# A change to a kernel

A Trainium2 kernel in raw Bass. Each change is traced through the code before it is run; then its result is given, and at the end why.

## The inputs

From the reference program:

~~~python
D_MODEL = 2048
BATCH = 1
SEQ = 256
DEPTH = 2
CHUNK = 64
EXPAND = 2
D_INNER = EXPAND * D_MODEL
HEAD_DIM = 128
N_HEADS = D_INNER // HEAD_DIM
N_LEFT_CHUNKS = 8
BAND = (N_LEFT_CHUNKS + 1) * CHUNK
REL_CLIP = 256
N_REL = 2 * REL_CLIP + 1
Q_BLOCK = 128
N_A_LAYERS = DEPTH // 2
N_B_LAYERS = DEPTH - N_A_LAYERS
EPS = 1e-6
NEG_INF = -1e30
N_META = 16
D_MIX = D_MODEL
CONV_W = D_MIX // 4
CONV_K = 31
HEAD_DIM_2 = 64
N_HEADS_2 = (D_MIX // 2) // HEAD_DIM_2
N_KV = 4
GROUP = N_HEADS_2 // N_KV
ATT_W = N_HEADS_2 * HEAD_DIM_2
KV_W = N_KV * HEAD_DIM_2
WINDOW = 128
BLOCK = 128
ROT_DIM = HEAD_DIM_2 // 4
ROPE_THETA = 500000.0
LRU_W = D_MIX // 4
LRU_HEADS = 8
LRU_HEAD_DIM = LRU_W // LRU_HEADS
LRU_CONV_K = 4
LRU_C = 8.0
IN_WIDTHS = (CONV_W, CONV_W, CONV_W,
             ATT_W, KV_W, KV_W, ATT_W,
             LRU_W, LRU_W)
IN_TOTAL = sum(IN_WIDTHS)
OUT_IN = CONV_W + ATT_W + LRU_W
LN_EPS = 1e-5
DEEPNORM_ALPHA = (2.0 * DEPTH) ** 0.25
NEG_INF_2 = -1e30
def setup_inputs(seed=0):
    out = dict(first_inputs(seed))
    for name, value in second_inputs(seed + 1).items():
        if name != "x":
            out[name + "_2"] = value
    return out
def setup_inputs(seed=0):
    import zlib
    import numpy as np
    out = dict(_drawn_inputs(seed))
    spreads = {}
    factors = {'a_norm': 8.0,
     'a_rel_bias': 8.0,
     'kv_norm': 8.0,
     'f_w': 2.912,
     'b_norm': 8.0,
     'final_norm': 2.888,
     'ln_in_g_2': 2.863,
     'conv_dw_b_2': 8.0,
     'conv_ln_g_2': 52.633,
     'conv_ln_b_2': 52.553,
     'conv_pw_b_2': 38.531,
     'attn_sinks_2': 48.367,
     'lru_conv_b_2': 8.0,
     'lru_ba_2': 200.0,
     'lru_bx_2': 64.0,
     'ln_in_b_2': 4.008}
    for name, (base, spread) in spreads.items():
        noise = np.random.default_rng([zlib.crc32(name.encode()), seed]).standard_normal(out[name].shape)
        drawn = base * np.exp(spread * noise) if base else spread * noise
        out[name] = __import__('jax').numpy.asarray(drawn.astype(out[name].dtype))
    for name, factor in factors.items():
        out[name] = (out[name] * factor).astype(out[name].dtype)
    return out
~~~

## The kernel

This version passes the check below. Parts that the changes do not touch are left out, as marked.

~~~python
from contextlib import ExitStack
import concourse.bass as bass
from concourse import mybir
import itertools
import numpy as np
F32 = mybir.dt.float32
F32R = mybir.dt.float32r
ALU = mybir.AluOpType
ACT = mybir.ActivationFunctionType
AX_X = mybir.AxisListType.X
P = 128
D = 2048
KT = D // P
S = 256
# ... lines 15 to 20 left out
PIECES = 4
# ... lines 22 to 33 left out
UNIT0 = {"A": 0, "B": UNITS_ATT + UNITS_OUT}
OUTPUT0 = {"A": 0, "B": UNITS_ATT + OUT_N}
# ... lines 36 to 42 left out
CT = 4
# ... lines 44 to 119 left out
        self.engine, self.sem, self.base, self.done = engine, sem, 0, 0
# ... lines 121 to 126 left out
VECTORS = ["a_norm", "b_norm", "kv_norm", "final_norm", "ln_in_g_2", "ln_in_b_2"]
def part_of(w, s, shape):
    return w[:, s, 0:1, :] if shape == "tile" else w[:, s, :, 0:P]
def build_program(nc, io, const_at):
    with ExitStack() as ctx:
# ... lines 132 to 143 left out
        proj = ctx.enter_context(nc.psum_tensor("proj", [P, 4, 512], F32))
        ps_s = ctx.enter_context(nc.psum_tensor("ps_s", [P, 2, 512], F32))
        ps_t = ctx.enter_context(nc.psum_tensor("ps_t", [P, 2, 512], F32))
        cum_dram = nc.dram_tensor("cumulative_log_forget", (HEADS, S), F32).ap()
        ident, ones = consts[:, 0:P], consts[:, P:2 * P]
        x1 = x_res[:, :, META:T]
# ... lines 150 to 153 left out
        h_kv, h_q = gated[:, 0:KT], gated[:, KT:2 * KT]
# ... lines 155 to 168 left out
        masks = {"A": one.take(384), "B": one.take(384)}
# ... lines 170 to 175 left out
        before = p_t.rearrange("p a b -> p (a b)")
# ... lines 177 to 268 left out
        x_turned = sem("x_turned")
        x_copied = sem("x_copied")
        x_copied_act = sem("x_copied_act")
        vec_turned = sem("vec_turned")
        vec_copied = sem("vec_copied")
# ... lines 274 to 281 left out
        h_hi = sem("h_hi")
        h_split = sem("h_split")
# ... lines 284 to 401 left out
        row_var_ready = sem("row_var_ready")
        row_root_ready = sem("row_root_ready")
        out_ready = sem("out_ready")
        w_of = {
            "A": [io["a_w_in"][0][:, c * INNER:(c + 1) * INNER] for c in range(QKVG)],
            "B": [io["b_w_in"][0][:, 0:INNER], io["kv_w"][:, 0:INNER], io["kv_w"][:, INNER:2 * INNER],
                  io["b_w_in"][0][:, INNER:2 * INNER]],
        }
        w_out_of = {"A": io["a_w_out"][0], "B": io["b_w_out"][0]}
        phases = ("A", "B")
        def gain(vector, k):
            column = VECTORS.index(vector) * KT + k
            return gains[:, column:column + 1]
        pair0 = {"A": 0, "B": PAIRS}
        spare_bank = 2 * ((OUTPUT_2 + LAYER_OUTPUTS * (DEPTH - 1) + O_OUT + OUT_N) % 2)
        SHIFT_BANKS = (((1, ps_t[:, 0, :]), (2, ps_t[:, 1, :]), (3, ps_s[:, 0, :])),
                       ((2, proj[:, spare_bank, :]), (3, proj[:, spare_bank + 1, :])))
        x_banks = [ps_t[:, 0, :], ps_t[:, 1, :], ps_s[:, 1, :], proj[:, 2, :], proj[:, 3, :], ps_s[:, 0, :], ps_t[:, 0, :], ps_t[:, 1, :]]
# ... lines 420 to 436 stand in the diff
                sp.dma_start(dst, c[:, at:at + n]).then_inc(consts_in, 16)
            load_unit(1, w_of["A"][1], 0, 0)
            sp.dma_start(fw, io["f_w"].rearrange("(k p) n -> p k n", p=P)).then_inc(consts_in, 16)
            sp.dma_start(fb, io["f_b"].rearrange("(a n) -> a n", a=1).to_broadcast([P, HEADS])).then_inc(consts_in, 16)
            def load_pair(phase, i, last, first=False):
                unit = UNIT0[phase] + QKVG * i
                n = pair0[phase] + i
                if first:
                    load_unit(unit + 2, w_of[phase][2], 0, i * UNIT_N)
                    sp.wait_ge(cum_copied, 1)
                    sp.dma_start(cum_dram, cum_row).then_inc(cum_stored, 16)
                    sp.wait_ge(cum_stored, 16)
                sp.wait_ge(bias_ready, n + 1)
                if phase == "A":
                    rb = io["a_rel_bias"]
                    src = bass.AP(rb.tensor, rb.offset + 2 * i * REL + (REL - 2 * S + P), [[1, P], [REL, 2], [1, S]])
                else:
                    src = bass.AP(cum_dram.tensor, 2 * i * S, [[0, P], [S, 2], [1, S]])
                sp.dma_start(bias_raw, src).then_inc(bias_landed, 16)
                for c in (3,) if first else (2, 3):
                    load_unit(unit + c, w_of[phase][c], 0, i * UNIT_N)
                if not last:
                    for c in (0, 1):
                        load_unit(unit + QKVG + c, w_of[phase][c], 0, (i + 1) * UNIT_N)
            for phase in phases:
                if phase == "B":
                    for c in (0, 1):
                        load_unit(UNIT0[phase] + c, w_of[phase][c], 0, 0)
# ... lines 465 to 468 left out
                with sp.Fori(0, OUT_N) as j:
                    for half in range(2):
                        load_unit(UNIT0[phase] + UNITS_ATT + 2 * j + half, w_out_of[phase], half * D, j * UNIT_N)
# ... lines 472 to 486 left out
            def rows_of(w, chunk, column):
                rows = w[chunk * PK * P:(chunk + 1) * PK * P, column:column + UNIT_N]
# ... lines 489 to 508 left out
            for l in range(DEPTH):
                w_in, w_out = io["w_in_2"][l], io["w_out_2"][l]
                for unit, column in enumerate(UNIT_COLUMNS):
                    for chunk in range(PIECES):
# ... lines 513 to 521 left out
                        load_piece(rows_of(w_in, chunk, column))
# ... lines 523 to 546 left out
        def _(pool):
            pool.wait_ge(consts_in, 16 * 5)
            for phase in phases:
                if phase == "B":
                    pool.wait_ge(cum_copied, 1)
                with pool.Fori(0, PAIRS) as i:
# ... lines 553 to 559 left out
                    if phase == "A":
# ... lines 561 to 585 left out
        def _(act):
            act.sem_inc(s_added, 1)
            act.sem_inc(o_2_taken, 1)
            def split_hi(unit, s):
                piece = unit * PIECES + s
                act.wait_ge(raw_landed[s], 16 * unit + 16)
                act.wait_ge(pieces_used, piece + 1)
                act.activation(w_hi[:, s], w_raw[:, s], ACT.Copy).then_inc(hi_ready, 1)
# ... lines 594 to 604 left out
                act.activation(norm_root, norm_mean, ACT.Sqrt).then_inc(root_ready, 1)
            def h_his(vector, dst, pairs):
                for pair_of_tiles in pairs:
                    for k in (2 * pair_of_tiles, 2 * pair_of_tiles + 1):
                        m = act.activation(dst[:, k, 0:S], x1[:, k, :], ACT.Identity, scale=gain(vector, k))
                    m.then_inc(h_hi, 1)
            c = io["shape_constants"]
            at, n = const_at["ident"]
            assert const_at["ones"] == (at + n, P)
            act.dma_start(consts[:, 0:2 * P], c[:, at:at + 2 * P]).then_inc(early_in, 16)
            act.dma_start(vec_rows[0:len(VECTORS) * KT, :], io["norm_rows"]).then_inc(early_in, 16)
            act.wait_ge(early_in, 16 * 2)
            act.activation(norm_spare[0:len(VECTORS) * KT, 0:1], vec_rows[0:len(VECTORS) * KT, 0:1], ACT.Copy)
            def copy_x(j):
                act.wait_ge(x_turned, j + 1)
                act.activation(x1[:, 2 * j:2 * j + 2, :], x_banks[j].rearrange("p (k s) -> p k s", k=2), ACT.Copy)\
                   .then_inc(x_copied_act, 1)
            def first_square(j):
# ... lines 623 to 640 stand in the diff
            act.activation(fw_hi, fw, ACT.Copy).then_inc(fw_hi_ready, 1)
            def gated_hi(og0, c):
                act.wait_ge(og_done, og0 + 2 * c + 3)
                act.activation(gated[:, 4 * c:4 * c + 4, 0:S], og[:, 4 * c:4 * c + 4, :], ACT.Copy).then_inc(og_hi, 1)
            def pair(phase, i, last, first=False):
                n = pair0[phase] + i
                unit = UNIT0[phase] + QKVG * i
                output = OUTPUT0[phase] + QKVG * i
                for s in range(PIECES):
                    split_hi(unit + 2, s)
                    if first and phase == "A" and s == 2:
                        root_of(0)
                copy_half(unit + 1, output + 1, 1)
                for s in range(PIECES):
                    split_hi(unit + 3, s)
                act.wait_ge(proj_free, output + 4)
                if first:
                    act.wait_ge(rstd_ready, phases.index(phase) + 1)
# ... lines 659 to 661 left out
                split_hi(unit + 4, 0)
                if last:
                    gated_hi(pair0[phase], 1)
                split_hi(unit + 4, 1)
# ... lines 666 to 670 left out
                split_hi(unit + 4, 2)
                if last:
                    gated_hi(pair0[phase], 2)
                split_hi(unit + 4, 3)
# ... lines 675 to 681 left out
                if not last:
                    for s in range(PIECES):
                        split_hi(unit + 5, s)
# ... lines 685 to 691 left out
            def raw_his(l, pairs):
                dst = raws[l][0]
                for pair_of_tiles in pairs:
                    for k in (2 * pair_of_tiles, 2 * pair_of_tiles + 1):
                        if l == 0:
                            m = act.activation(dst[:, k, META:T], x1[:, k, :], ACT.Identity, scale=raw_gain[:, k:k + 1])
                        else:
                            m = act.activation(dst[:, k, 0:T], x_res[:, k, :], ACT.Identity, scale=vecs[:, l - 1, k:k + 1])
                    m.then_inc(raw_hi_ready, 1)
            for phase in phases:
                r = phases.index(phase)
                if phase == "B":
                    h_his("b_norm", h_q, range(0, 3))
                    act.wait_ge(z_rows_done, 1)
                    act.activation(z_rows, ps_s[0:2 * HEADS, 0, :], ACT.Copy).then_inc(z_rows_copied, 1)
                    h_his("b_norm", h_q, range(3, 4))
                    root_of(r)
                    h_his("b_norm", h_q, range(4, 8))
                    split_hi(UNIT0[phase] + 1, 0)
                    split_hi(UNIT0[phase] + 1, 1)
                    act.wait_ge(gate_exp_in, 1)
                    act.activation(gate_t, gate_u, ACT.Exp, scale=-1.0).then_inc(gate_exp, 1)
                    split_hi(UNIT0[phase] + 1, 2)
                    split_hi(UNIT0[phase] + 1, 3)
# ... lines 716 to 722 left out
                for c in range(8):
                    if 1 <= c < 5:
                        gated_hi(og0, c + 3)
                    split_hi(unit + 1 + c // 4, c % 4)
                def out_update(phase, j, bank, last=False):
# ... lines 728 to 734 left out
                    if last:
                        if phase == "A":
                            h_his("kv_norm", h_kv, (7,))
                        else:
                            raw_his(0, (7,))
                    act.activation(squares, x1[:, bass.ds(2 * j, 2), :], ACT.Square).then_inc(squared, 1)
                out_update(phase, 0, 0)
                with act.Fori(0, (OUT_N - 2) // 2) as m:
                    for jj in range(2):
                        j = 2 * m + 1 + jj
                        u = unit + 2 * j
                        for half in range(2):
                            for s in range(PIECES):
                                split_hi(u + 1 + half, s)
# ... lines 749 to 751 left out
                for s in range(PIECES):
                    split_hi(u + 1, s)
# ... lines 754 to 756 left out
                for s in range(PIECES):
                    pairs = (2 * s, 2 * s + 1) if s < 3 else (6,)
                    if phase == "A":
                        h_his("kv_norm", h_kv, pairs)
                    else:
                        raw_his(0, pairs)
                    split_hi(u + 2, s)
# ... lines 764 to 772 left out
            for l in range(DEPTH):
# ... lines 774 to 800 left out
                def affine(c):
                    act.wait_ge(ln_scaled, 4 * l + c + 1)
                    for k in range(4 * c, 4 * c + 4):
                        m = act.activation(x_res[:, k, :], x_res[:, k, :], ACT.Identity, scale=gain_in[:, k:k + 1],
# ... lines 805 to 855 left out
                def shift_kv(which, dst):
                    act.wait_ge(kv_fixed, 2 * l + which + 1)
                    for t in range(2):
                        m = act.activation(dst[:, t, :], dst[:, t, :], ACT.Identity, bias=raw_sides[:, U_K + which, t, 1:2])
# ... lines 860 to 868 left out
                for t in range(CT):
                    m = act.activation(val[:, t, :], val[:, t, :], ACT.Identity, bias=raw_sides[:, t // 2, t % 2, 1:2])
# ... lines 871 to 873 left out
                for t in range(CT):
                    b = VEC["conv_dw_b"] + t
                    m = act.activation(conv[:, t, live], c_pad[:, t, live], ACT.Identity, scale=tap_columns[:, l, t:t + 1],
# ... lines 877 to 932 left out
                def take_recurrent(t):
# ... lines 934 to 938 left out
                    for n, dst in ((0, lru_r), (1, lru_i)):
                        column = CT * n + t
                        m = act.activation(dst[:, t, :], banks[:, n, 0:T], ACT.Tanh, scale=0.5,
                                           bias=half_gate_b[:, l, column:column + 1])
# ... lines 943 to 954 left out
                for i in range(PAIRS_2):
# ... lines 956 to 964 left out
                    if i == 2:
# ... lines 966 to 968 left out
                        for t in range(CT):
                            b = VEC["lru_conv_b"] + t
                            m = act.activation(rc[:, t, :], r_pad[:, t, 0:T], ACT.Identity, scale=vec[:, w + t:w + t + 1],
# ... lines 972 to 1041 left out
                for t in range(CT):
                    m = act.activation(conv[:, t, live], conv[:, t, live], ACT.Identity, scale=half_ln[:, l, 0, t:t + 1],
# ... lines 1044 to 1060 left out
                for half in range(2):
                    act.wait_ge(pieces_used, p0 + N_PW + half + 1 + PIECES)
                    banks = (ps_t, ps_s)[half]
                    for e in range(2):
                        t = 2 * half + e
                        b = VEC["conv_pw_b"] + t
                        m = act.activation(conv[:, t, live], banks[:, e, live], ACT.Identity, bias=vec[:, b:b + 1])
# ... lines 1068 to 1124 left out
        def _(pe):
            pe.sem_inc(pieces_used, PIECES)
            def multiply(unit, bank, rhs, first=True, last=True, chunk_wait=None, summed=False):
                for s in range(PIECES):
# ... lines 1129 to 1131 left out
                    for kk in range(PK):
                        k = s * PK + kk
                        for t in range(2):
                            cols = slice(t * P, (t + 1) * P)
                            end = k == KT - 1
                            if summed:
                                out = proj[:, 2 * bank + t, 0:S]
                                pe.matmul(out, w_hi[:, s, kk, cols], rhs[:, k, 0:S], start=first and k == 0, stop=False)
                                pe.matmul(out, w_hi[:, s, kk, cols], rhs[:, k, S:512], start=False, stop=False)
                            else:
                                pe.matmul(proj[:, 2 * bank + t, :], w_hi[:, s, kk, cols], rhs[:, k, :],
                                          start=first and k == 0, stop=False)
                            m = pe.matmul(proj[:, 2 * bank + t, 0:S], w_lo[:, s, kk, cols], rhs[:, k, 0:S],
                                          start=False, stop=last and end)
                    m.then_inc(pieces_used, 1)
            def multiply_values(unit, bank, operand_kv):
                for s in range(PIECES):
                    pe.wait_ge(pieces_split, unit * PIECES + s + 1 + PIECES)
                    for kk in range(PK):
                        k = s * PK + kk
                        for t in range(2):
                            hi = operand_kv[:, k, t * P:(t + 1) * P]
                            lo = operand_kv[:, k, S + t * P:S + (t + 1) * P]
                            pe.matmul(proj[:, 2 * bank + t, :], hi, w_both[:, s, kk].rearrange("p a n -> p (a n)"),
                                      start=k == 0, stop=False)
                            m = pe.matmul(proj[:, 2 * bank + t, 0:UNIT_N], lo, w_hi[:, s, kk, :], start=False, stop=k == KT - 1)
                    m.then_inc(pieces_used, 1)
            def norm_sum(n, ready):
                pe.wait_ge(sumsq_ready, ready)
                pe.matmul(ps_t[:, 0, 0:S], ones, sumsq[:, 0, :], start=True, stop=False)
                m = pe.matmul(ps_t[:, 0, 0:S], ones, sumsq[:, 1, :], start=False, stop=True)
                if n < 2:
                    for t in range(2):
                        for a in range(2):
                            m = pe.matmul(ps_t[:, 1, t:t + 1], sumsq[:, a, t * P:(t + 1) * P], ones[:, 0:1],
                                          start=a == 0, stop=a == 1)
                m.then_inc(norm_summed, 1)
            pe.wait_ge(early_in, 16 * 2)
            pe.transpose(ps_s[:, 0, 0:len(VECTORS) * KT], vec_rows[0:len(VECTORS) * KT, :],
                         ident[0:len(VECTORS) * KT, 0:len(VECTORS) * KT]).then_inc(vec_turned, 1)
            for j in range(KT // 2):
                if j % 2 == 0:
                    pe.wait_ge(x_landed[j // 2], 16)
                if j == 5:
# ... lines 1176 to 1181 stand in the diff
                        m = pe.transpose(x_banks[j][:, kk * S + t * P:kk * S + (t + 1) * P],
                                         x_in[:, t, k * P:(k + 1) * P], ident)
                m.then_inc(x_turned, 1)
            def pair(phase, i, last, first=False):
                n = pair0[phase] + i
                unit = UNIT0[phase] + QKVG * i
                output = OUTPUT0[phase] + QKVG * i
                other = h_q if phase == "A" else h_kv
# ... lines 1190 to 1197 stand in the diff
                if first and phase == "A":
                    norm_sum(0, 8)
                pe.wait_ge(proj_free, output + 3)
                multiply_values(unit + 2, 0, other)
                pe.wait_ge(scaled, 3 * n + 2)
                pe.wait_ge(og_done, n + 1)
                for h in range(2):
                    pe.matmul(ps_s[:, h, 0:P], q_t[:, h, 0:P], k_t[:, h, 0:P], start=True, stop=True)
                    m = pe.matmul(ps_s[:, h, P:384], q_t[:, h, P:S], k_t[:, h, :], start=True, stop=True)
                m.then_inc(scores_done, 1)
                multiply(unit + 3, 1, h_q)
                pe.wait_ge(p_ready, n + 1)
                for h in range(2):
                    for c in range(3):
                        m = pe.transpose(ps_t[:, h, c * P:(c + 1) * P], scores[:, h, (0, P, 2 * P)[c]:(0, P, 2 * P)[c] + P], ident)
                m.then_inc(turned, 1)
                if not last:
                    pe.wait_ge(proj_free, output + 5)
                    multiply(unit + 4, 0, h_q)
# ... lines 1217 to 1223 left out
            def gates():
                pe.wait_ge(fw_split, 1)
                for k in range(KT):
                    if k % 2 == 0:
                        pe.wait_ge(h_split, KT // 2 + k // 2 + 1)
# ... lines 1229 to 1260 left out
            for phase in phases:
# ... lines 1262 to 1264 left out
                h0 = 0 if phase == "A" else KT
                pe.wait_ge(proj_free, OUTPUT0[phase] + 1)
                def first_wait(s):
# ... lines 1268 to 1271 left out
                    pe.wait_ge(h_split, h0 + 2 * s + 2)
                multiply(UNIT0[phase], 0, h_q, chunk_wait=first_wait)
# ... lines 1274 to 1295 left out
            def products(out, s, kk, cols, hi, lo, first, last):
                pe.matmul(out, w_hi[:, s, kk, cols], hi, start=first, stop=False)
                pe.matmul(out, w_hi[:, s, kk, cols], lo, start=False, stop=False)
                return pe.matmul(out, w_lo[:, s, kk, cols], hi, start=False, stop=last)
# ... lines 1300 to 1304 left out
            def multiply_piece(banks, operand_2, chunk, first, last, cols, halfway=None, counted=True):
                s = next_split()
                for kk in range(PK):
                    if kk == PK // 2 and halfway is not None:
                        halfway()
                    k = chunk * PK + kk
                    for t in range(2):
                        m = products(banks[:, t, cols], s, kk, slice(t * P, (t + 1) * P), operand_2[0][:, k, cols],
                                     operand_2[1][:, k, cols], first and kk == 0, last and kk == PK - 1)
                if counted:
                    m.then_inc(pieces_used, 1)
            for l in range(DEPTH):
# ... lines 1317 to 1320 left out
                def pieces(output, operand_2, chunks, cols=live, halfway=None, counted=True):
# ... lines 1322 to 1339 left out
                for chunk in range(PIECES):
                    pe.wait_ge(raw_split, OUT_N * l + 2 * chunk + 2)
                    pieces(0, raw, (chunk,), slice(0, RAW_T))
                    if chunk == 1:
                        mean_sums()
                pieces(1, raw, (0, 1, 2, 3), slice(0, RAW_T))
                pieces(2, raw, (0, 1, 2), slice(0, RAW_T))
                square_sums()
                pieces(2, raw, (3,), slice(0, RAW_T))
                for unit in range(3, RAW_UNITS):
                    pieces(unit, raw, (0, 1, 2, 3), slice(0, RAW_T))
# ... lines 1351 to 1363 left out
                for chunk in range(PIECES):
                    pe.wait_ge(in_split, 4 * l + chunk + 1)
                    pieces(U_Q, norm, (chunk,))
                pieces(U_Q + 1, norm, (0, 1, 2, 3))
                pieces(U_Q + 2, norm, (0,))
                turn_values()
                pieces(U_Q + 2, norm, (1,))
                double_meta_values()
                pieces(U_Q + 2, norm, (2, 3))
                pieces(U_Q + 3, norm, (0, 1, 2, 3))
# ... lines 1374 to 1422 left out
                def recurrent_gates():
# ... lines 1424 to 1428 left out
                    for t in range(CT):
# ... lines 1430 to 1432 left out
                        if t == 3:
                            pieces(U_PAIR + 6, norm, (3,), counted=False)
# ... lines 1435 to 1441 left out
                for i in range(PAIRS_2):
# ... lines 1443 to 1446 left out
                    pieces(unit, norm, (0,), cols)
                    if i == 0:
                        score(0)
                        pieces(unit, norm, (1, 2, 3), cols)
# ... lines 1451 to 1459 left out
                    pieces(unit, norm, (1,), cols, halfway=lambda: turn_meta_probabilities(i - 1))
                    head_values(i - 1)
                    pieces(unit, norm, (2,), cols)
# ... lines 1463 to 1470 left out
                    pieces(unit, norm, (3,), cols)
                pe.wait_ge(c_mean_ready, l + 1)
                pieces(U_CGATE, norm, (0,))
                turn_probabilities(7)
                pieces(U_CGATE, norm, (1,), halfway=lambda: turn_meta_probabilities(7))
                head_values(7)
                pieces(U_CGATE, norm, (2, 3))
                pieces(U_CGATE + 1, norm, (0, 1, 2, 3))
                def token_pieces(output, groups):
                    bank = 2 * ((o0 + output) % 2)
                    for group in groups:
# ... lines 1482 to 1484 left out
                        for kk in range(PK):
                            k = group * PK + kk
                            for t in range(2):
                                tokens = slice(META + t * P, META + (t + 1) * P)
                                pe.matmul(proj[:, bank + t, :], y[0][:, k, tokens], w_both[:, s, kk].rearrange("p a n -> p (a n)"),
                                          start=k == 0, stop=False)
                                m = pe.matmul(proj[:, bank + t, 0:UNIT_N], y[1][:, k, tokens], w_hi[:, s, kk, :],
                                              start=False, stop=k == KT - 1)
                        m.then_inc(pieces_used, 1)
                def turn_residual(c):
# ... lines 1495 to 1497 left out
                    for kk in range(4):
                        for t in range(2):
                            m = pe.transpose((ps_t, ps_s)[c % 2][:, t, kk * P:(kk + 1) * P],
                                             x_res[:, 4 * c + kk, META + t * P:META + (t + 1) * P], ident)
                    m.then_inc(residual_turned, 1)
                def project(output, groups):
                    if l + 1 < DEPTH:
                        pieces(output, y, groups)
# ... lines 1506 to 1513 left out
                for banks in (ps_t, ps_s):
                    s = next_split()
                    for e in range(2):
                        for kk in range(CT):
                            m = products(banks[:, e, live], s, kk, slice(e * P, (e + 1) * P), y[0][:, 12 + kk, live],
                                         y[1][:, 12 + kk, live], kk == 0, kk == CT - 1)
# ... lines 1520 to 1540 left out
                if l + 1 == DEPTH:
# ... lines 1542 to 1545 left out
                    for t in range(2):
                        tokens = slice(META + t * P, META + (t + 1) * P)
                        for group in range(PIECES):
# ... lines 1549 to 1551 left out
                            for kk in range(PK):
                                k = group * PK + kk
                                out = proj[:, bank + t, 0:UNIT_N]
                                pe.matmul(out, y[0][:, k, tokens], w_hi[:, s, kk, :], start=k == 0, stop=False)
                                pe.matmul(out, y[0][:, k, tokens], w_lo[:, s, kk, :], start=False, stop=False)
                                m = pe.matmul(out, y[1][:, k, tokens], w_hi[:, s, kk, :], start=False, stop=k == KT - 1)
# ... lines 1558 to 1565 left out
        def _(dve):
# ... lines 1567 to 1571 left out
            def split_lo(unit, s):
                dve.wait_ge(hi_ready, unit * PIECES + s + 1)
                dve.tensor_tensor(w_lo[:, s], w_raw[:, s], w_hi[:, s].bitcast(F32), ALU.subtract).then_inc(pieces_split, 1)
# ... lines 1575 to 1597 left out
                dve.wait_ge(norm_summed, n + 1)
                m = dve.tensor_scalar(norm_mean[:, 0:S], ps_t[:, 0, 0:S], 1.0 / D, EPS, ALU.mult, ALU.add)
                if n < 2:
                    m = dve.tensor_scalar(norm_mean[:, S:S + 2], ps_t[:, 1, 0:2], 1.0 / D, EPS, ALU.mult, ALU.add)
                m.then_inc(mean_ready, 1)
            def reciprocal_of_root(n):
                dve.wait_ge(root_ready, n + 1)
                step(dve.reciprocal(norm_rstd, norm_root))
                refine(norm_rstd, norm_mean, norm_spare).then_inc(rstd_ready, 1)
                dve.wait_ge(rstd_ready, n + 1)
            def h_los(first, vector, dst, pairs):
                for pair_of_tiles in pairs:
                    dve.wait_ge(h_hi, first + pair_of_tiles + 1)
                    for k in (2 * pair_of_tiles, 2 * pair_of_tiles + 1):
                        m = dve.scalar_tensor_tensor(dst[:, k, S:512], x1[:, k, :], gain(vector, k),
                                                     dst[:, k, 0:S].bitcast(F32), ALU.mult, ALU.subtract)
                    m.then_inc(h_split, 1)
            step(dve.memset(sumsq, 0.0))
# ... lines 1616 to 1637 stand in the diff
                dve.wait_ge(og_hi, 8 * r + c + 1)
                chunk = slice(4 * c, 4 * c + 4)
                dve.tensor_tensor(gated[:, chunk, S:512], og[:, chunk, :], gated[:, chunk, 0:S].bitcast(F32), ALU.subtract)\
                   .then_inc(og_split, 1)
            dve.wait_ge(fw_hi_ready, 1)
            dve.tensor_tensor(fw_lo, fw, fw_hi.bitcast(F32), ALU.subtract).then_inc(fw_split, 1)
            def pair(phase, i, last, first=False):
                n = pair0[phase] + i
                unit = UNIT0[phase] + QKVG * i
                output = OUTPUT0[phase] + QKVG * i
                for s in range(PIECES):
                    split_lo(unit + 2, s)
                    if first and phase == "A" and s == 2:
                        mean_squares(0)
                        reciprocal_of_root(0)
                        dve.wait_ge(proj_free, output + 3)
                        scale_by_rstd(q_t, SCALE)
                take_scaled(output + 1, 1, k_t)
                for s in range(PIECES):
                    split_lo(unit + 3, s)
# ... lines 1658 to 1663 left out
                split_lo(unit + 4, 0)
# ... lines 1665 to 1669 left out
                split_lo(unit + 4, 1)
# ... lines 1671 to 1679 left out
                split_lo(unit + 4, 2)
                if last:
                    gated_lo(phases.index(phase), 2)
                split_lo(unit + 4, 3)
# ... lines 1684 to 1686 left out
                if not last:
                    split_lo(unit + 5, 0)
                dve.wait_ge(tanh_done, n + 1)
                dve.scalar_tensor_tensor(tanh_g, tanh_g, 1.0, g_t, ALU.add, ALU.mult).then_inc(silu_ready, 1)
                if not last:
                    for s in range(1, PIECES):
                        split_lo(unit + 5, s)
# ... lines 1694 to 1721 left out
            def raw_parts_los(l):
                dve.wait_ge(raw_parts_hi, l + 1)
                hi, lo = raws[l]
                dve.tensor_tensor(lo[:, :, T:RAW_T], raw_columns, hi[:, :, T:RAW_T].bitcast(F32), ALU.subtract)
                if l == 0:
                    dve.tensor_tensor(lo[:, :, 0:META], raw_meta, hi[:, :, 0:META].bitcast(F32), ALU.subtract)
            def raw_los(l, pairs):
                hi, lo = raws[l]
                for pair_of_tiles in pairs:
                    dve.wait_ge(raw_hi_ready, OUT_N * l + pair_of_tiles + 1)
                    for k in (2 * pair_of_tiles, 2 * pair_of_tiles + 1):
                        if l == 0:
                            m = dve.scalar_tensor_tensor(lo[:, k, META:T], x1[:, k, :], raw_gain[:, k:k + 1],
                                                         hi[:, k, META:T].bitcast(F32), ALU.mult, ALU.subtract)
                        else:
                            m = dve.scalar_tensor_tensor(lo[:, k, 0:T], x_res[:, k, :], vecs[:, l - 1, k:k + 1],
                                                         hi[:, k, 0:T].bitcast(F32), ALU.mult, ALU.subtract)
# ... lines 1739 to 1761 left out
            for phase in phases:
                r = phases.index(phase)
                if phase == "B":
                    h_los(KT // 2, "kv_norm", h_kv, (7,))
                    split_lo(UNIT0[phase], 3)
                    dve.wait_ge(squared, 8 * (r + 1))
                    dve.tensor_tensor(sumsq, sumsq, squares, ALU.add).then_inc(sumsq_ready, 1)
                    h_los(KT, "b_norm", h_q, range(0, 3))
                    mean_squares(r)
                    h_los(KT, "b_norm", h_q, range(3, 4))
                    reciprocal_of_root(r)
                    h_los(KT, "b_norm", h_q, range(4, 8))
                    split_lo(UNIT0[phase] + 1, 0)
                    split_lo(UNIT0[phase] + 1, 1)
                    forget_gates()
                    split_lo(UNIT0[phase] + 1, 2)
                    split_lo(UNIT0[phase] + 1, 3)
# ... lines 1779 to 1787 left out
                for c in range(8):
                    if 1 <= c < 5:
                        gated_lo(r, c + 3)
                    split_lo(unit + 1 + c // 4, c % 4)
                    if c == 0:
                        gate_heads(pair0[phase] + PAIRS - 1, 2 * (PAIRS - 1))
                def out_update(j, bank, last=False):
                    output = OUTPUT0[phase] + UNITS_ATT + j
                    xs = x1[:, bass.ds(2 * j, 2), :]
# ... lines 1797 to 1806 left out
                    if phase == "B":
# ... lines 1808 to 1811 left out
                        for t in range(2):
                            column = VECTORS.index("final_norm") * KT + 2 * j + t
                            m = dve.scalar_tensor_tensor(ln_sums[:, t:t + 1, META:T], x1[:, bass.ds(2 * j + t, 1), :],
                                                         gains[:, bass.ds(column, 1)], ln_sums[:, t:t + 1, META:T],
# ... lines 1816 to 1829 left out
                with dve.Fori(0, (OUT_N - 2) // 2) as m:
                    for jj in range(2):
                        j = 2 * m + 1 + jj
                        u = unit + 2 * j
                        for half in range(2):
                            for s in range(PIECES):
                                split_lo(u + 1 + half, s)
# ... lines 1837 to 1839 left out
                for s in range(PIECES):
                    split_lo(u + 1, s)
# ... lines 1842 to 1844 left out
                for s in range(PIECES):
                    pairs = (2 * s, 2 * s + 1) if s < 3 else (6,)
                    if phase == "A":
                        h_los(KT // 2, "kv_norm", h_kv, pairs)
                    else:
                        raw_los(0, pairs)
                    if s < 3:
                        split_lo(u + 2, s)
                out_update(j, 1, last=True)
                if phase == "B":
                    split_lo(u + 2, 3)
            dve.wait_ge(squared, 24)
            dve.tensor_tensor(sumsq, sumsq, squares, ALU.add).then_inc(sumsq_ready, 1)
            def over(row, n):
                return row.unsqueeze(1).to_broadcast([P, n, row.shape[-1]])
            next_lo = itertools.count(PIECE_2 + PIECES)
            def lo(count):
                for _ in range(count):
                    p = next(next_lo)
# ... lines 1864 to 1870 stand in the diff
                vec = vecs[:, l, :]
                (in_hi, in_lo), (y_hi, y_lo) = norms[l], ys[l]
                live = slice(0 if l + 1 < DEPTH else META, T)
                def centre(c):
                    if l == 0:
                        if c == 0:
                            dve.tensor_tensor(x_res[:, :, 0:META], x_res[:, :, 0:META],
                                              ln_mu[:, 0:META].unsqueeze(1).to_broadcast([P, KT, META]), ALU.subtract)
                        for k in range(4 * c, 4 * c + 4):
                            m = dve.scalar_tensor_tensor(x1[:, k, :], x1[:, k, :], gain("final_norm", k), ln_mu[:, META:T],
                                                         ALU.mult, ALU.subtract)
                    else:
                        chunk = x_res[:, 4 * c:4 * c + 4, :]
                        m = dve.tensor_tensor(chunk, chunk, over(ln_mu, 4), ALU.subtract)
                    m.then_inc(centred, 1)
                def add_squares(n):
                    dve.wait_ge(ln_squared, 4 * l + n + 2)
                    if n:
# ... lines 1889 to 1893 left out
                def in_lo_of(c):
                    rows = slice(4 * c, 4 * c + 4)
                    dve.wait_ge(in_hi_ready, 4 * l + c + 1)
                    dve.tensor_tensor(in_lo[:, rows, 0:T], x_res[:, rows, :], in_hi[:, rows, 0:T].bitcast(F32), ALU.subtract)\
# ... lines 1898 to 2003 left out
                def add_taps(count):
                    for tap in range(taps_done[0], taps_done[0] + count):
                        dve.wait_ge(conv_tap, TAPS * l + tap)
                        for t in range(CT):
                            m = dve.scalar_tensor_tensor(conv[:, t, live], c_pad[:, t, live.start + tap:T + tap],
                                                         tap_columns[:, l, CT * tap + t:CT * tap + t + 1],
                                                         conv[:, t, live], ALU.mult, ALU.add)
                        m.then_inc(conv_tap, 1)
                    taps_done[0] += count
# ... lines 2013 to 2019 left out
                lo(1)
                dve.wait_ge(proj_free, o0 + U_V + 3)
                fix(v_raw, U_V, kv_fixed)
                lo(2)
                rotate(0, k_raw, 1.0, slice(0, T))
                add_taps(1)
                lo(2)
                add_taps(1)
                lo(1)
                copy_values()
                lo(1)
                spread_meta_values()
                add_taps(TAPS_DURING[0] - 2)
                lo(1)
                rotate_queries(0)
                lo(1)
                add_taps(TAPS_DURING[1])
# ... lines 2037 to 2043 stand in the diff
                    by_head = s2.rearrange("p c h -> p h c")
                    meta_by_head = sms[i % 2][0:META].rearrange("p c h -> p h c")
                    dve.tensor_tensor(by_head[:, :, 0:144], mask_2[:, 0:144].unsqueeze(1).to_broadcast([P, 2, 144]),
                                      ps_s[:, :, 0:144], ALU.subtract)
                    m = dve.tensor_tensor(by_head[:, :, 146:418], mask_2[:, 144:416].unsqueeze(1).to_broadcast([P, 2, T]),
                                          ps_s[:, :, 144:416], ALU.subtract)
                    if l + 1 < DEPTH:
                        m = dve.tensor_tensor(meta_by_head[:, :, 0:META],
                                              mask_2[0:META, META:2 * META].unsqueeze(1).to_broadcast([META, 2, META]),
                                              ps_s[0:META, :, 416:432], ALU.subtract)
                    step(m)
                    dve.wait_ge(sinks_in, n + 1)
                    dve.tensor_reduce(neg_max[:, 0, :], by_head[:, :, 0:145], AX_X, ALU.min)
                    m = dve.tensor_reduce(neg_max[:, 1, :], by_head[:, :, 145:418], AX_X, ALU.min)
                    if l + 1 < DEPTH:
                        m = dve.tensor_reduce(neg_max[0:META, 2, :], meta_by_head, AX_X, ALU.min)
                    m.then_inc(neg_max_ready, 1)
                def recurrent_taps(tap):
                    w = VEC["lru_conv_w"] + CT * tap
                    dve.wait_ge(rc_tap, 4 * l + tap)
                    for t in range(CT):
                        m = dve.scalar_tensor_tensor(rc[:, t, :], r_pad[:, t, tap:tap + T], vec[:, w + t:w + t + 1], rc[:, t, :],
                                                     ALU.mult, ALU.add)
                    m.then_inc(rc_tap, 1)
                def y_lo_of(count, src, rows, cols=live):
                    dve.wait_ge(y_hi_ready, 7 * l + count)
                    return dve.tensor_tensor(y_lo[:, rows, cols], src[:, :, cols], y_hi[:, rows, cols].bitcast(F32), ALU.subtract)\
                              .then_inc(y_split, 1)
                conv_sums = proj[:, 2 * ((o0 + U_PAIR + 6) % 2) + 1, live]
                def silu_of(count, dst, half):
                    dve.wait_ge(gate_tanh, 5 * l + count)
# ... lines 2075 to 2086 stand in the diff
                        dve.tensor_tensor(conv[:, :, live], conv[:, :, live], over(c_mu[:, live], CT), ALU.subtract).then_inc(c_centred, 1)
                        dve.wait_ge(lru_taken, CT * l + 4)
                        dve.wait_ge(rc_tap, 4 * l + 4)
                        dve.scalar_tensor_tensor(lru_i, lru_i, 1.0, rc, ALU.add, ALU.mult).then_inc(lru_ix, 1)
                    dve.wait_ge(exp_2_done, PAIRS_2 * l + i + 1)
                    m = dve.reciprocal(sums_2[:, 0:2, :], sums_2[:, 0:2, :])
                    if l + 1 < DEPTH:
                        m = dve.reciprocal(sums_2[0:META, 2, :], sums_2[0:META, 2, :])
                    m.then_inc(recip_2_ready, 1)
                    lo(1)
                    if 2 <= i < 5:
                        recurrent_taps(i - 1)
                    if i < 2:
                        rotate_queries(2 + i)
                    if i == 6:
                        silu_of(1, r_gates, r_gates)
                    if i == 5:
                        y_lo_of(1, rc, slice(8, 12), slice(0, T))
# ... lines 2105 to 2111 left out
                    add_taps(max(0, taps_now - 1))
# ... lines 2113 to 2223 left out
            def row_mean(t):
# ... lines 2225 to 2231 left out
                step(dve.tensor_scalar(chunk_off[:, t, :], chunk_mean[:, t, :], minus_mean[:, at], None, ALU.subtract))
# ... lines 2233 to 2309 left out
~~~

## The check

Each version is built for the chip and then run in the instruction-level simulator with its race detector on. The run must end, and the outputs must be finite and agree with the reference within bounds. A version can fail by a data race, a semaphore race, a deadlock, NaN or inf, wrong values, a read of memory that it has not written, or a refusal by the build. The simulator fills memory that was never written with NaN and refuses most reads of bytes that still belong to an earlier tile. The race detector takes semaphore waits and drains, with what follows from them, as order. Queue order serves between TensorE's matmuls and transposes, except in the row-tile case below; on another engine it does not order a compute instruction's write after an earlier compute instruction's read, whatever the distance. It also counts as data races, when nothing orders them, two engines on one PSUM bank and 32-partition quadrant, reads included; two matmuls from different row tiles of one tiling mode into one bank and quadrant; and two Pool instructions in which different Q7 cores both read or both write the same 16 partitions, the cores being counted from each operand's start partition. A wait on an engine's compute instruction covers its earlier compute instructions. Most reads of SBUF or PSUM bytes last written under another tensor's name are refused, padding included.

## Change 1, to the kernel above

~~~diff
--- before.py
+++ after.py
@@ -420,17 +420,22 @@
         block = ctx.enter_context(nc.Block())
         @block.sync
         def _(sp):
-            def load_unit(unit, w, row0, column):
-                for s in range(PIECES):
+            def load_unit(unit, w, row0, column, pieces=range(PIECES)):
+                for s in pieces:
                     sp.wait_ge(pieces_split, unit * PIECES + s + 1)
                     rows = w[row0 + s * PK * P:row0 + (s + 1) * PK * P, :]
                     src = rows.rearrange("(k p) n -> p k n", p=P)[:, :, bass.ds(column, UNIT_N)]
                     sp.dma_start(w_raw[:, s], src).then_inc(raw_landed[s], 16)
-            for c in range(4):
+            def load_x(c):
                 columns = slice(c * D // 4, (c + 1) * D // 4)
                 sp.dma_start(x_in[:, :, columns], io["x"][0, :, columns].rearrange("(t p) n -> p t n", p=P))\
                   .then_inc(x_landed[c], 16)
-            load_unit(0, w_of["A"][0], 0, 0)
+            load_x(0)
+            load_x(1)
+            load_unit(0, w_of["A"][0], 0, 0, (0,))
+            load_x(2)
+            load_x(3)
+            load_unit(0, w_of["A"][0], 0, 0, (1, 2, 3))
             c = io["shape_constants"]
             for dst, name in ((tri, "tri"), (masks["A"], "mask_a"), (masks["B"], "mask_b")):
                 at, n = const_at[name]
@@ -623,18 +628,32 @@
                 if j >= 2:
                     act.wait_ge(sumsq_ready, j - 1)
                 act.activation(first_squares[j % 2], x1[:, 2 * j:2 * j + 2, :], ACT.Square).then_inc(squared, 1)
+            def h_his_of_turned(j):
+                act.wait_ge(x_turned, j + 1)
+                for kk in range(2):
+                    m = act.activation(h_q[:, 2 * j + kk, 0:S], x_banks[j][:, kk * S:(kk + 1) * S], ACT.Identity,
+                                       scale=gain("a_norm", 2 * j + kk))
+                m.then_inc(h_hi, 1)
+            act.wait_ge(vec_copied, 1)
             for s in range(PIECES):
-                copy_x(2 * s + 1)
+                h_his_of_turned(2 * s)
                 if s == 0:
-                    act.wait_ge(vec_copied, 1)
-                act.wait_ge(x_copied, s + 1)
-                h_his("a_norm", h_q, (2 * s,))
+                    split_hi(0, 0)
+                h_his_of_turned(2 * s + 1)
+                if s == 0:
+                    copy_x(1)
+                else:
+                    split_hi(0, s)
+            copy_x(3)
+            split_hi(1, 0)
+            copy_x(5)
+            copy_x(7)
+            for s in range(PIECES):
+                if s >= 1:
+                    split_hi(1, s)
+                act.wait_ge(x_copied, (1, 3, 3, 4)[s])
+                first_square(2 * s)
                 act.wait_ge(x_copied_act, s + 1)
-                h_his("a_norm", h_q, (2 * s + 1,))
-                split_hi(0, s)
-            for s in range(PIECES):
-                split_hi(1, s)
-                first_square(2 * s)
                 first_square(2 * s + 1)
             copy_half(UNIT0["A"], OUTPUT0["A"], 0)
             act.wait_ge(consts_in, 16 * 5)
@@ -1176,6 +1195,7 @@
                     pe.wait_ge(vec_copied, 1)
                 if j >= 6:
                     pe.wait_ge((x_copied, x_copied_act)[j % 2], 1)
+                    pe.wait_ge(h_split, j - 5)
                 for kk in range(2):
                     for t in range(2):
                         k = 2 * j + kk
@@ -1190,8 +1210,8 @@
                 pe.wait_ge(proj_free, output + 2)
                 def first_wait(s):
                     if phase == "A" and s == 0:
-                        pe.wait_ge(x_copied, KT // 4)
-                        pe.wait_ge(x_copied_act, KT // 4)
+                        pe.wait_ge(x_copied, 2)
+                        pe.wait_ge(x_copied_act, 2)
                     if phase == "B" and s == 2:
                         running_sums()
                 multiply(unit + 1, 1, other, chunk_wait=first_wait if first else None)
@@ -1616,22 +1636,36 @@
             dve.wait_ge(vec_turned, 1)
             dve.tensor_copy(gains[:], ps_s[:, 0, 0:len(VECTORS) * KT]).then_inc(vec_copied, 1)
             dve.wait_ge(vec_copied, 1)
+            def copy_x(j):
+                dve.wait_ge(x_turned, j + 1)
+                dve.tensor_copy(x1[:, 2 * j:2 * j + 2, :], x_banks[j].rearrange("p (k s) -> p k s", k=2)).then_inc(x_copied, 1)
+            def h_los_of_turned(j):
+                dve.wait_ge(h_hi, j + 1)
+                for kk in range(2):
+                    k = 2 * j + kk
+                    m = dve.scalar_tensor_tensor(h_q[:, k, S:512], x_banks[j][:, kk * S:(kk + 1) * S], gain("a_norm", k),
+                                                 h_q[:, k, 0:S].bitcast(F32), ALU.mult, ALU.subtract)
+                m.then_inc(h_split, 1)
+            copy_x(0)
             for s in range(PIECES):
-                dve.wait_ge(x_turned, 2 * s + 1)
-                dve.tensor_copy(x1[:, 4 * s:4 * s + 2, :], x_banks[2 * s].rearrange("p (k s) -> p k s", k=2))\
-                   .then_inc(x_copied, 1)
+                h_los_of_turned(2 * s)
+                if s == 0:
+                    split_lo(0, 0)
+                h_los_of_turned(2 * s + 1)
                 if s >= 1:
-                    h_los(0, "a_norm", h_q, (2 * s - 2, 2 * s - 1))
-                    split_lo(0, s - 1)
-            h_los(0, "a_norm", h_q, (KT // 2 - 2, KT // 2 - 1))
-            split_lo(0, 3)
+                    split_lo(0, s)
+            copy_x(4)
+            split_lo(1, 0)
+            copy_x(2)
+            copy_x(6)
             def first_sum(j):
                 dve.wait_ge(squared, j + 1)
                 if j >= 1:
                     dve.wait_ge(sumsq_ready, j)
                 dve.tensor_tensor(sumsq, sumsq, first_squares[j % 2], ALU.add).then_inc(sumsq_ready, 1)
             for s in range(PIECES):
-                split_lo(1, s)
+                if s >= 1:
+                    split_lo(1, s)
                 first_sum(2 * s)
                 first_sum(2 * s + 1)
             def gated_lo(r, c):
@@ -1864,7 +1898,7 @@
                     s = p % PIECES
                     dve.wait_ge(hi_ready, p + 1)
                     dve.tensor_tensor(w_lo[:, s], w_raw[:, s], w_hi[:, s].bitcast(F32), ALU.subtract).then_inc(pieces_split, 1)
-            TAPS_DURING = (3, 4, 3, 3, 3, 3, 3, 3, 2, 3, 0)
+            TAPS_DURING = (3, 4, 3, 3, 3, 3, 3, 4, 4, 0)
             for l in range(DEPTH):
                 p0 = PIECE_2 + LAYER_PIECES * l
                 o0 = OUTPUT_2 + LAYER_OUTPUTS * l
@@ -2037,7 +2071,6 @@
                 lo(1)
                 rotate_queries(1)
                 lo(3)
-                add_taps(TAPS_DURING[2])
                 def score_maxima(i):
                     n = PAIRS_2 * l + i
                     dve.wait_ge(scores_2_done, n + 1)
@@ -2075,12 +2108,9 @@
                     dve.scalar_tensor_tensor(dst[:, :, live], gate_tanh_of[count - 1][:, :, live], 1.0, half[:, :, live], ALU.add, ALU.mult).then_inc(gate_used, 1)
                     dve.wait_ge(gate_used, 5 * l + count)
                 for i in range(PAIRS_2):
-                    if i == 0:
-                        lo(1)
                     score_maxima(i)
-                    if i >= 1:
-                        lo(1)
-                    taps_now = TAPS_DURING[3 + i]
+                    lo(1)
+                    taps_now = TAPS_DURING[2 + i]
                     add_taps(min(1, taps_now))
                     if i == 7:
                         dve.wait_ge(c_mu_ready, l + 1)
~~~

### Trace

1. The hunks, in order.
- H1 (SP): `load_unit` gains `pieces`. Order becomes x0, x1, unit 0 piece 0, x2, x3, unit 0 pieces 1-3. Touches `x_in`, `w_raw`, `x_landed`, `raw_landed`, `pieces_split`.
- H2 (ACT): new `h_his_of_turned(j)` reads PSUM `x_banks[j]`, writes `h_q[:, k, 0:S]`, increments `h_hi`. `copy_x(1,3,5,7)`, `split_hi` and `first_square` move. Waits on `x_copied` become (1,3,3,4).
- H3 (PE): for j >= 6 a new wait `h_split >= j - 5`.
- H4 (PE): `first_wait` lowers `x_copied` and `x_copied_act` from 4 to 2.
- H5 (DVE): new `copy_x(j)` and `h_los_of_turned(j)`, both reading `x_banks[j]`. Copies go in the order 0, 4, 2, 6. `split_lo` moves.
- H6-H8 (DVE): `TAPS_DURING` shortened, one `add_taps` removed, `lo(1)` always after `score_maxima(i)`, index `2 + i`.

2. Banks. `x_banks`: j0 `ps_t[:,0]`, j1 `ps_t[:,1]`, j2 `ps_s[:,1]`, j3 `proj[:,2]`, j4 `proj[:,3]`, j5 `ps_s[:,0]`, j6 `ps_t[:,0]`, j7 `ps_t[:,1]`. Each is 512 fp32 over 128 partitions, one whole bank in all four quadrants. Before the change each bank had one reader: DVE for even j, ACT for odd j. Now every bank is read by both engines. The Trainium skill, "PSUM — Partial Sum Buffer", states that a ScalarE read and a VectorE read on one bank and quadrant collide, same bytes or not, and the check counts such a pair as a race.

3. Bank j0. Are ACT's and DVE's reads ordered?
- DVE: `dve.tensor_copy(gains[:], ps_s[:, 0, ...]).then_inc(vec_copied, 1)`, `dve.wait_ge(vec_copied, 1)`, then `copy_x(0)`: `dve.wait_ge(x_turned, 1)` and a `tensor_copy` out of `ps_t[:,0]`, incrementing `x_copied` to 1.
- ACT: `act.wait_ge(vec_copied, 1)`, then `h_his_of_turned(0)`: `act.wait_ge(x_turned, 1)` and two activations out of `ps_t[:,0]`, incrementing `h_hi` to 1.
- ACT after DVE? `vec_copied` comes from the `gains` copy, which precedes `copy_x(0)`. ACT's first wait on `x_copied` is in the later `first_square` loop. `x_turned` = 1 comes from PE at j = 0, which waited only on `early_in` and `x_landed[0]`.
- DVE after ACT? `copy_x(0)` has no wait on `h_hi`. The first such wait is in `h_los_of_turned(0)`, after it.
- All lines of both sequences are printed. Both engines are released by the same two events, `vec_copied` = 1 and `x_turned` = 1, and read the same bank with no edge either way. This is an unordered pair on every schedule.

4. Bank j1. ACT runs `h_his_of_turned(1)` (`h_hi` = 2), then at s = 0 `copy_x(1)`, reading `ps_t[:,1]` after only `x_turned >= 2`. DVE's `h_los_of_turned(1)` waits `h_hi >= 2` and reads `ps_t[:,1]`. That wait covers the two activations, not the `copy_x(1)` issued after them. ACT's next waits before the copy involve no DVE semaphore later than `vec_copied`: `split_hi(0, 0)` waits on `raw_landed[0]` and `pieces_used >= 1`, the latter met by PE's initial `sem_inc`. A second ACT/DVE pair on one bank follows.

5. Banks j2 to j7, the hi/lo pair. `h_los_of_turned(j)` waits `h_hi >= j + 1`, so the DVE read follows the ACT read: j = 2 needs 3, j = 7 needs 8. The later copies:
- DVE `copy_x(4)`, `copy_x(2)`, `copy_x(6)` follow `h_los_of_turned(7)`, whose wait `h_hi >= 8` covers all ACT hi reads. ACT reads no even bank later. Closed.
- ACT `copy_x(3)` on `proj[:,2]` follows `split_hi(0, 3)`, with waits on `raw_landed[3]` and `pieces_used >= 4`. ACT has waited `x_turned >= 8`; PE at j = 7 waited `h_split >= 2`, which covers DVE only through `h_los_of_turned(1)`. DVE's read of j3 (`h_split` = 4) is not covered: another unordered pair.
- `copy_x(5)` and `copy_x(7)` follow `split_hi(1, 0)`, which waits `pieces_used >= 5`. That needs PE's piece 0, gated by `h_split >= 2`, and `raw_landed[0] >= 32`, gated through SP by `pieces_split`; the initial value of that counter is left out. No printed wait reaches `h_split` 6 or 8.

6. PE reuse of `ps_t` (H3). j = 6 waits `x_copied >= 1` and `h_split >= 1`: DVE's copy and lo read of j0, and through `h_hi` ACT's read. j = 7 waits `x_copied_act >= 1` and `h_split >= 2`: ACT's `copy_x(1)` and DVE's lo read of j1. Both overwrites are guarded. j = 5 overwrites `ps_s[:,0]` after `vec_copied >= 1`.

7. `first_wait` at 2 (H4). `multiply(unit + 1, 1, ...)` writes `proj[:, 2]` and `proj[:, 3]`, j3 and j4. `x_copied_act` = 2 is `copy_x(3)`, `x_copied` = 2 is DVE's `copy_x(4)`, issued after all lo reads, so the wait covers them. Closed by the new copy order.

8. `first_square` waits. DVE counts: 1 is j0, 2 is j4, 3 is j2, 4 is j6. s = 0 needs j0 (1), s = 1 needs j2 (3), s = 2 needs j4 (2, met by 3), s = 3 needs j6 (4). `x_copied_act >= s + 1` gives j1, j3, j5, j7. The tuple fits.

9. Cycle test. ACT `h_his_of_turned(6)` needs `x_turned >= 7`, so `h_split >= 1`, which needs `h_hi >= 1`, already given. `h_his_of_turned(7)` needs `h_split >= 2`: DVE passes `split_lo(0, 0)` on `hi_ready >= 1`, issued by ACT before `h_his_of_turned(1)`, and `copy_x(1)` is issued at s = 0. SP's `load_unit(0, ..., (0,))` before x2 waits `pieces_split >= 1`; all four such waits for unit 0 already stood before any split could run, so they rest on an initial increment in lines left out. `split_hi(1, 0)` needs PE piece 0, which needs `h_split >= 2` and a split piece, both earlier. No cycle appears in the printed lines.

10. Operands. `scalar_tensor_tensor` takes one PSUM tensor, one SBUF tensor and an SBUF pointer scalar, all from partition 0: one PSUM tensor input is the permitted number. ACT reading fp32 PSUM with a pointer scale is legal. `gains` is written by DVE before `vec_copied`, which both engines wait on. `h_q` halves are written before PE's `h_split` wait.

11. Taps (H6-H8). Old sum: 3+4+3+3+3+3+3+3+2+3+0 = 30. New: 3+4+3+3+3+3+3+4+4+0 = 30, with ten entries; `2 + i` for i = 0..7 reaches index 9, in range. At i = 7 the count is 0 in both. The `lo` count per trip stays one; only at i = 0 does it move after `score_maxima(0)`. PE at i = 0 issues `pieces(unit, norm, (0,))` then `score(0)`; whether that piece's split precedes the moved `lo(1)` depends on lines left out.

12. Ranking. The j0 pair of step 3 comes at the kernel's very start, is certain on every schedule, and rests on printed lines only. Steps 4 and 5 add further pairs on j1 and j3. The open question of step 11 lies far later. The forecast is a PSUM bank conflict between ACT's `h_his_of_turned(0)` and DVE's `copy_x(0)` on `ps_t[:, 0]`, reported as a data race.

Verdict before the run: it fails with a data race (chance of passing: 4 in 100).

### Result

The version failed with a data race.

~~~text
PsumBankConflict: PSUM bank conflict (core 0): Activation READ(ps_t) and the earlier DVE READ(ps_t) both use PSUM bank 6, partitions 0-31, and nothing orders them: the earlier instruction is DVE instruction #3 and engine Activation is only synchronized with DVE instructions through #2.
Prior Instruction I-13605 : DVE TensorCopy wait:S[x_turned]>=1 out=[dt.float32@x_res_set+16:[[4352, 128], [272, 2], [1, 256]]] in=[dt.float32@ps_t_set:[[1024, 128], [1, 512]]]  update:S[x_copied]++1
Current Instruction I-1305 : ACT Activation wait:S[x_turned]>=1 out=[dt.float32r@operand_set+9216:[[17536, 128], [1, 256]]] in=[dt.float32@ps_t_set:[[1024, 128], [1, 256]], 0, dt.float32@gains_set:[[96, 128], [1, 1]], 0] func=ActivationFunctionType.Identity 
~~~

## Trying a fix

Step 3 found this: Activation's `h_his_of_turned(0)` and DVE #3, `copy_x(0)`, share bank 6; Activation knows DVE only through #2. `copy_x(0)` must follow `h_hi` 1. Steps 4 and 5 name the sister slip: ACT's copies of j1, j3, j5, j7 must follow `h_split` j + 1.

~~~diff
--- before.py
+++ after.py
@@ -623,4 +623,5 @@
             def copy_x(j):
                 act.wait_ge(x_turned, j + 1)
+                act.wait_ge(h_split, j + 1)
                 act.activation(x1[:, 2 * j:2 * j + 2, :], x_banks[j].rearrange("p (k s) -> p k s", k=2), ACT.Copy)\
                    .then_inc(x_copied_act, 1)
@@ -1639,4 +1640,5 @@
             def copy_x(j):
                 dve.wait_ge(x_turned, j + 1)
+                dve.wait_ge(h_hi, j + 1)
                 dve.tensor_copy(x1[:, 2 * j:2 * j + 2, :], x_banks[j].rearrange("p (k s) -> p k s", k=2)).then_inc(x_copied, 1)
             def h_los_of_turned(j):
~~~

Each bank is now read in a chain: ACT's high half, then DVE's reads, with ACT's copy after `h_split` j + 1. No cycle is seen: `copy_x(1)` needs `h_split` 2, for which `h_hi` 2 and `hi_ready` 1 are already issued, and the later copies need only splits issued before them. The main risk is the moved `lo(1)` of step 11, which could deadlock behind `score_maxima(0)`; left-out aliases are a smaller one. Chance of passing: 77 in 100.

The patched version passed the check.

The run confirms that the waits close the reported pair and leave no deadlock or race in the simulator; the patched version was not run on a chip. No run tested either hunk alone. The patch cures the fault and keeps the whole change. It gives up the overlap of ACT's and DVE's reads of one bank. The new `h_hi` wait is already met for j = 4, 2 and 6. Moving `copy_x(0)` behind `h_los_of_turned(0)` would also order j0.

## Why change 1 failed

The deciding rule is in the message and in the Trainium skill, "PSUM — Partial Sum Buffer": two engines on one bank and quadrant collide, read against read included. Before the change each transposed tile in `x_banks` had a single reader, DVE for even j and ACT for odd j, so the copies needed no wait between the two.

By the same page, overlapping ScalarE and VectorE reads raise error status 1004 and mostly return wrong data, so a chip would show that where they overlap (not run).

The trace in hindsight. Step 3 decided it and holds. Two statements are inexact, and neither bears on the verdict. Step 2's one reader per bank before the change overlooks `ps_s[:, 0, :]`, which DVE also read for `gains`; PE's `vec_copied` wait of step 6 orders that read before j5. Step 11's one `lo` per trip overlooks the second `lo(1)` printed after `recip_2_ready`, which the change leaves alone. The further pairs of steps 4 and 5 (j1, j3, j5, j7) were never reported, since the run stopped first; the patched version orders each of them. Step 5 on `copy_x(5)` and `copy_x(7)`, step 9 on the initial `pieces_split` value and step 11 on the moved `lo(1)` rested on left-out lines. The patched version keeps the SP order, the shortened `TAPS_DURING` (sum 30) and the moved `lo(1)`, and it passed, which settles the doubts of steps 9 and 11 for the simulator.

To carry over. When a change gives a PSUM bank a second reading engine, list every ScalarE and VectorE read of that bank and find, for each pair of one read from each engine in a shared quadrant, an order made by waits or drains: a semaphore raised by one read (or a later compute instruction or drain of its engine) and awaited before the other, directly or through a chain over other engines. A shared wait on the TensorE producer alone does not order them.
